# A change to a kernel

A Trainium2 kernel in raw Bass. Each change is traced through the code before it is run; then its result is given, and at the end why.

## The inputs

From the reference program:

~~~python
D_MODEL = 2048
BATCH = 1
SEQ = 256
DEPTH = 1
CONV_CH = 1024
CONV_K = 31
N_HEADS = 8
QK_NOPE = 128
QK_ROPE = 64
V_HEAD = 128
QK_HEAD = QK_NOPE + QK_ROPE
Q_LORA = 768
KV_LORA = 512
ATTN_CH = N_HEADS * V_HEAD
MIX_WIDTH = CONV_CH + ATTN_CH
IN_COLS = 2 * CONV_CH + Q_LORA + KV_LORA + QK_ROPE
ROPE_THETA = 10000.0
Q_BLOCK = 128
D_FF = ((8 * D_MODEL // 3 + 255) // 256) * 256
EPS = 1e-6
MIX_WIDTH_2 = D_MODEL
HEAD_DIM = 128
ATTN_WIDTH = MIX_WIDTH_2 // 2
ATTN_HEADS = ATTN_WIDTH // HEAD_DIM
KV_HEADS = 2
GQA_GROUP = ATTN_HEADS // KV_HEADS
WINDOW = 128
ATTN_BLOCK = 128
GLA_WIDTH = MIX_WIDTH_2 - ATTN_WIDTH
GLA_HEADS = 4
GLA_KEY_WIDTH = GLA_WIDTH // 2
GLA_DK = GLA_KEY_WIDTH // GLA_HEADS
GLA_DV = GLA_WIDTH // GLA_HEADS
GLA_DECAY_RANK = 16
GLA_GATE_NORMALIZER = 16.0
GLA_CHUNK = 64
D_FF_2 = 5632
CONV_WIDTH = 3
NORM_EPS = 1e-6
IN_TOTAL = sum(IN_WIDTHS)
_drawn_inputs = setup_inputs
def setup_inputs(seed=0):
    out = dict(first_inputs(seed))
    for name, value in second_inputs(seed + 1).items():
        if name != "x":
            out[name + "_2"] = value
    return out
def setup_inputs(seed=0):
    import zlib
    import numpy as np
    out = dict(_drawn_inputs(seed))
    spreads = {}
    factors = {'conv_ln_b': 3.958,
     'norm1_g_2': 5.277,
     'attn_q_norm_g_2': 8.0,
     'attn_k_norm_g_2': 8.0,
     'attn_sink_2': 8.0,
     'gla_ba_fwd_2': 7.547,
     'gla_ba_bwd_2': 7.451,
     'gla_out_norm_g_2': 8.0,
     'norm2_g_2': 5.915,
     'conv_b_2': 6.333}
    for name, (base, spread) in spreads.items():
        noise = np.random.default_rng([zlib.crc32(name.encode()), seed]).standard_normal(out[name].shape)
        drawn = base * np.exp(spread * noise) if base else spread * noise
        out[name] = __import__('jax').numpy.asarray(drawn.astype(out[name].dtype))
    for name, factor in factors.items():
        out[name] = (out[name] * factor).astype(out[name].dtype)
    return out
~~~

## The kernel

This version passes the check below. Parts that the changes do not touch are left out, as marked.

~~~python
from contextlib import ExitStack
import numpy as np
import concourse.bass as bass
from concourse import mybir
F32 = mybir.dt.float32
F32R = mybir.dt.float32r
I32 = mybir.dt.int32
ALU = mybir.AluOpType
ACT = mybir.ActivationFunctionType
X = mybir.AxisListType.X
P = 128
SEQ = 256
TOK = SEQ // P
DM = 2048
KD = DM // P
NB = 512
EPS = 1e-6
RING = 4
MASKED = -3.0e38
CONV = 1024
CC = CONV // P
TAPS = 31
HEADS = 8
# ... lines 24 to 26 left out
QC, KVC = QL // P, KVL // P
Z1 = QL + KVL + ROPE
DFF = 5632
FC = DFF // P
FB = DFF // NB
THETA = 10000.0
HD = 128
KVH = 2
GH, DK, DV, RANK, CHUNK = 4, 128, 256, 16, 64
# ... lines 36 to 38 left out
QA, KA, VA, QG, KG, VG, GG, LR = 0, 1024, 1280, 1536, 2048, 2560, 3584, 4608
B2_ORDER = [9, 3, 4, 5, 6, 7, 2, 1, 8, 0]
GLA0, GLA_STEP = 51, 5
# ... lines 42 to 49 stand in the diff
    SHAPES.extend([(kc, width(b)) for b in range(blocks) for kc in tiles])
    return start
IN1_COLS = [(0, 512), (1024, 512), (512, 512), (1536, 512), (2048, 448), (2496, 448), (2944, 448)]
T_IN1 = _phase(7, [2] * 8, lambda b: IN1_COLS[b][1])
# ... lines 54 to 56 left out
T_FF1 = _phase(2 * FB, [2] * 8, lambda b: NB)
DN_TILES = [2] * 20 + [1] * 4
T_DN1 = _phase(4, DN_TILES, lambda b: NB)
T_IN2 = _phase(10, [2] * 8, lambda b: W2)
T_OUT2 = _phase(8, [2] * 4, lambda b: NB)
T_FF2 = _phase(2 * FB, [2] * 8, lambda b: NB)
# ... lines 63 to 67 left out
F_XT1, F_LAT, F_MIX1, F_XT2, F_FF1 = 0, 8, 13, 17, 25
F_XT3 = F_FF1 + 2 * FB
F_MIX2, F_XT4 = F_XT3 + 8, F_XT3 + 16
GAINS = [("pre_mix_norm", KD), ("q_norm", QC), ("kv_norm", KVC), ("conv_b", CC), ("conv_ln_g", CC),
         ("conv_ln_b", CC), ("conv_out_norm", CC), ("attn_out_norm", CC), ("pre_ffn_norm", KD),
         ("norm1_g_2", KD), ("norm2_g_2", KD)]
G_AT, _n = {}, 0
for _name, _k in GAINS:
# ... lines 76 to 81 stand in the diff
        def sb(name, shape, dt=F32):
            return ctx.enter_context(nc.sbuf_tensor(name, shape, dt))
        def overlay(tensors, stay=False):
# ... lines 85 to 93 left out
        x_sb = sb("x_sb", [P, TOK, DM])
# ... lines 95 to 97 left out
        ident = sb("ident", [P, P])
        ones = sb("ones", [P, P])
        gains = sb("gains", [P, G_ROWS])
# ... lines 101 to 109 left out
        invf = sb("invf", [P, 96])
        ss = sb("ss", [P, 64])
        ms = sb("ms", [P, 64])
        rstd = sb("rstd", [P, 64])
# ... lines 114 to 116 left out
        sinkb = sb("sinkb", [P, HEADS])
        decay = sb("decay", [P, 2, GH * NCH])
        y_dn, _, grow_dn = overlay([("y_dn", [P, TOK * DM], F32), ("under_grow", [P, DM], F32), ("grow_dn", [P, DM], F32)])
        hT_hi = sb("hT_hi", [P, KD, SEQ], F32R)
        hT_lo = sb("hT_lo", [P, KD, SEQ], F32R)
        z1, uT, cv, q1, kv1, attn1, qkT, qpeT, att1_s, att1_p, kpe, kpeT = overlay([
# ... lines 123 to 136 left out
        _, y_out = overlay([("under_y", [P, taken], F32), ("y_out", [P, TOK * DM], F32)])
        z2, gb, qT2, kT2, fac, kaT, gqk, gla_g, at_sb = overlay([
# ... lines 139 to 150 left out
        rows, = overlay([("rows", [P, 8, P], F32)])
# ... lines 152 to 155 left out
        ps = ctx.enter_context(nc.psum_tensor("ps", [P, 8, NB], F32))
# ... lines 157 to 163 left out
        hi_ready, lo_ready, tile_used = sem("hi_ready"), sem("lo_ready"), sem("tile_used")
        gemm_free = [sem("gemm_free0"), sem("gemm_free1")]
        tp_ready, tp_hi, tp_free = sem("tp_ready"), sem("tp_hi"), sem("tp_free")
        x_landed, params_landed, late_landed, grow_landed, out_landed = (
            sem("x_landed"), sem("params_landed"), sem("late_landed"), sem("grow_landed"), sem("out_landed"))
        rows_landed = sem("rows_landed")
        ident_ready, consts_ready, masks_ready = sem("ident_ready"), sem("consts_ready"), sem("masks_ready")
        rows_T, gains_ready = sem("rows_T"), sem("gains_ready")
# ... lines 172 to 176 left out
        at_T, at_qk, at_S, at_max, at_exp, at_PT, at_pT, at_PV, at_out = (
# ... lines 178 to 182 left out
        row_sq, row_y, x_new = sem("row_sq"), sem("row_y"), sem("x_new")
# ... lines 184 to 191 left out
        qk_normed, at_sum, half_added = sem("qk_normed"), sem("at_sum"), sem("half_added")
        def chunks(w):
            return w[0].rearrange("(c p) n -> p c n", p=P)
        w_in, w_uq, w_ukv, w_out = chunks(a["w_in"]), chunks(a["w_uq"]), chunks(a["w_ukv"]), chunks(a["w_out"])
        w_gate, w_up, w_down = chunks(a["w_gate"]), chunks(a["w_up"]), chunks(a["w_down"])
        w_in2, w_out2, w_up2, w_down2 = (chunks(a["w_in_2"]), chunks(a["w_out_2"]), chunks(a["w_up_2"]),
# ... lines 198 to 200 left out
        def cols(n, w=NB):
            return bass.ts(n, w)
        def in_sbuf(eng, B, base=0):
            eng.wait_ge(gemm_free[B % 2], base + B // 2 + 1)
# ... lines 205 to 212 left out
        QK_PARTS = [("k", 8, 2, 6, 1), ("qa", 4, 4, 7, 0), ("qb", 0, 4, 9, 0)]
        gb_flat = gb[:].rearrange("p a d n -> p (a d n)")
        ps_flat = ps[:].rearrange("p b n -> p (b n)")
        ss4 = ss[:, 56:64]
        block = ctx.enter_context(nc.Block())
        @block.sync
# ... lines 219 to 224 stand in the diff
                if c0 >= RING:
                    sp.wait_ge(lo_ready, c0 - RING + 1 + step)
                sp.dma_start(raw[:, s, :kc, :width], w[:, k0:k0 + kc, at]).then_inc(raw_landed[s], 16)
            def load_block(c0, step, w, tiles, at):
                k0 = 0
                for n, kc in enumerate(tiles):
                    load(c0 + n, step, w, k0, at)
                    k0 += kc
            def rows_phase(c0, w, tiles):
                T = len(tiles)
# ... lines 235 to 242 stand in the diff
                load_block(T_UKV + 2 * b, 0, w_ukv, [2] * 2, cols(b))
            for half in range(2):
                for n in range(4):
                    for i in range(4):
                        load(T_OUT1 + 16 * half + 4 * n + i, 0, w_out, CC * (1 - half) + 2 * i, cols(n))
# ... lines 248 to 253 left out
            for b, n in enumerate(B2_ORDER):
                load_block(T_IN2 + 8 * b, 0, w_in2, [2] * 8, slice(n * W2, (n + 1) * W2))
            for g in range(16):
# ... lines 257 to 263 stand in the diff
            for n in range(4):
                sp.wait_ge(row_y, 9 + n)
                sp.dma_start(out[0, :, cols(n)].rearrange("(t p) n -> p t n", p=P), x_sb[:, :, cols(n)])\
                  .then_inc(out_landed, 16)
            sp.wait_ge(out_landed, 16 * 4)
# ... lines 269 to 277 left out
        def r_of(tensor, name, lo=0, n=None):
            at, k = R[name]
            return tensor[:, at + lo:at + lo + (k - lo if n is None else n)]
        @block.gpsimd
        def _(pool):
# ... lines 283 to 292 left out
            for at, sign in ((0, 1), (2 * P, 1), (3 * P, -1)):
                step(pool.affine_select(out=masks[:, at:at + P], in_=masks[:, at:at + P], compare_op=ALU.is_ge,
                                        fill=MASKED, base=0, pattern=[[-sign, P]], channel_multiplier=sign))
            for d, (m, c) in enumerate([(-1, 1), (1, -1)]):
                step(pool.affine_select(out=tri[:, d, :], in_=tri[:, d, :], compare_op=ALU.is_ge, fill=0.0,
                                        base=0, pattern=[[c, P]], channel_multiplier=m))
                step(pool.affine_select(out=tri[:, d, 0:CHUNK], in_=tri[:, d, 0:CHUNK], compare_op=ALU.is_ge,
                                        fill=0.0, base=CHUNK - 1, pattern=[[0, CHUNK]], channel_multiplier=-1))
                step(pool.affine_select(out=tri[:, d, CHUNK:P], in_=tri[:, d, CHUNK:P], compare_op=ALU.is_ge,
                                        fill=0.0, base=-CHUNK, pattern=[[0, CHUNK]], channel_multiplier=1))
            step(pool.tensor_copy(gmask[:], tri[:]))
            step(pool.affine_select(out=gmask[:, 1, :], in_=gmask[:, 1, :], compare_op=ALU.is_gt, fill=0.0,
                                    base=0, pattern=[[-1, P]], channel_multiplier=1))
            pool.iota(posf[:, 1, :], pattern=[[P, TOK]], base=0, channel_multiplier=1,
                      allow_small_or_imprecise_dtypes=True).then_inc(masks_ready, 1)
            def conv_pair(g):
                c, base = 4 * g + 2, (TAPS - 1) * g
# ... lines 310 to 324 left out
            def rotate(part):
# ... lines 326 to 328 left out
                x1, x2 = qk[:, :, :, 0:half], qk[:, :, :, half:HD]
# ... lines 330 to 352 left out
        def _(pe):
            def gemm_tile(c0, step, A, k0, banks, start, stop):
                kc, width = SHAPES[c0]
                s = c0 % RING
                pe.wait_ge(lo_ready, c0 + 1 + step)
                for k in range(kc):
                    for t in range(TOK):
                        o = banks(t, width)
                        first, last = start and k == 0, stop and k == kc - 1
                        xh, xl = A[0][:, k0 + k, t * P:(t + 1) * P], A[1][:, k0 + k, t * P:(t + 1) * P]
                        wh, wl = w_hi[:, s, k, :width], w_lo[:, s, k, :width]
                        pe.matmul(o, xh, wh, start=first, stop=False)
                        pe.matmul(o, xh, wl, start=False, stop=False)
                        mm = pe.matmul(o, xl, wh, start=False, stop=last)
                mm.then_inc(tile_used, 1)
            def pair(p):
                return lambda t, width: ps[:, 2 * p + t, :width]
            H = (hT_hi, hT_lo)
            def fill(F, src, n, wait=None):
                if F >= 4:
                    pe.wait_ge(tp_free, F - 3)
                for k in range(2):
                    for t in range(TOK):
                        mm = pe.transpose(ps[:, 4 + F % 4, k * SEQ + t * P:k * SEQ + (t + 1) * P],
                                          src[:, t, (2 * n + k) * P:(2 * n + k + 1) * P], ident[:])
                mm.then_inc(tp_ready, 1)
            def with_fills(c0, F, src, ready, banks):
                for n in range(4):
                    ready(n)
                    fill(F + n, src, n)
                for n in range(8):
                    pe.wait_ge(tp_free, F + n + 1)
                    gemm_tile(c0 + n, 0, H, 2 * n, banks, n == 0, n == 7)
                    if n < 4:
                        ready(n + 4)
# ... lines 388 to 415 stand in the diff
                    pe.wait_ge(tp_free, 8)
                for f in range(2):
# ... lines 418 to 443 left out
            def up_tiles(first, lo, hi):
                for g in range(lo, hi):
# ... lines 446 to 449 left out
                    pe.wait_ge(tp_free, F_LAT + n + 1)
# ... lines 451 to 529 left out
            for g in range(32):
                half, b, i = g // 16, g // 4, g % 4
                if g == 2:
                    pe.wait_ge(conv_tap, TAPS * CC // 2)
                    pe.wait_ge(pool_add, 2 * (TAPS - 1))
                    pe.wait_ge(tp_free, F_MIX1 + 4)
# ... lines 536 to 554 left out
                if g < 4:
                    pe.wait_ge(tp_free, F_MIX1 + i + 1)
# ... lines 557 to 559 left out
            def rows_tiles(c0, step, A, tiles, lo, hi, banks):
                k0 = sum(tiles[:lo])
                for n in range(lo, hi):
                    gemm_tile(c0 + n, step, A, k0, banks, n == 0, n == len(tiles) - 1)
                    k0 += tiles[n]
            def rows_rest(c0, A, tiles):
                T = len(tiles)
# ... lines 567 to 573 stand in the diff
            def ff1_turn(j):
                pe.wait_ge(gemm_free[1], G_FF1 + 1 + j)
                for f in range(2):
                    pe.wait_ge(tp_free, F_FF1 + f - 1 + 2 * j)
# ... lines 578 to 592 left out
            A = (aT_hi, aT_lo)
            pe.wait_ge(gemm_free[0], G_FF1 + FB)
            rows_tiles(T_DN1, 0, A, DN_TILES, 0, 4, pair(0))
            ff1_turn(FB - 1)
            rows_tiles(T_DN1, 0, A, DN_TILES, 4, 20, pair(0))
# ... lines 598 to 604 stand in the diff
                    if n == 0:
                        pe.wait_ge(gemm_free[b % 2], G_IN2 + b // 2)
                    gemm_tile(T_IN2 + g, 0, H, 2 * n, pair(b % 2), n == 0, n == 7)
            in2_tiles(8, 12)
            in_sbuf(pe, 0, G_IN2)
            pe.wait_ge(tp_free, F_XT3 + 8)
# ... lines 611 to 736 left out
            def attn2_S(i):
                g = HEAD_ORDER[i] * KVH // HEADS
                pe.wait_ge(at_qk, HEADS + i // 2 + 1)
                if i == 0:
                    pe.wait_ge(kpe_ready, 5)
                    pe.wait_ge(tp_free, F_MIX2 + 3)
# ... lines 743 to 748 left out
            def attn2_PT(i):
                pe.wait_ge(at_exp, HEADS + i + 1)
                if i == 0:
                    pe.wait_ge(tp_free, F_MIX2 + 4)
# ... lines 753 to 758 left out
            def attn2_PV(i):
                g = HEAD_ORDER[i] * KVH // HEADS
                pe.wait_ge(at_pT, HEADS + i + 1)
                if i >= 1:
                    pe.wait_ge(at_out, HEADS + i)
# ... lines 764 to 769 left out
            def attn2_fill(p):
                pe.wait_ge(at_out, HEADS + 2 * p + 2)
                pe.wait_ge(at_qk, HEADS + min(p + 2, 4))
                pe.wait_ge(tp_free, F_MIX2 + 4 + p)
                for k in range(2):
                    h = HEAD_ORDER[2 * p + k]
                    for t in range(TOK):
# ... lines 777 to 782 stand in the diff
                    gated_fill(80 - MIX_FILL + g)
                if g % 4 == 0 and g // 4 < 4:
# ... lines 785 to 794 left out
                if g < 16:
                    b, i = g // 4, g % 4
                    k0 = CC + 2 * i
                    if g < 4:
                        pe.wait_ge(tp_free, F_MIX2 + i + 1)
                    if i == 0 and b == 1:
                        pe.wait_ge(gemm_free[1], G_FF2)
                    if i == 0 and b >= 2:
                        pe.wait_ge(half_added, b - 1)
# ... lines 804 to 816 stand in the diff
                for c in range(4):
                    for t in range(TOK):
# ... lines 819 to 825 stand in the diff
            ff_tiles(T_FF2 + 8, 0, 1, 4, 8)
            with pe.Fori(1, FB) as j:
                pe.wait_ge(gemm_free[0], G_FF2 + j)
                ff_tiles(T_FF2, 16 * j, 0, 0, 4)
# ... lines 830 to 837 left out
            pe.wait_ge(gemm_free[0], G_FF2 + FB)
            rows_tiles(T_DN2, 0, A, DN_TILES, 0, 4, pair(0))
            pe.wait_ge(ct_free, 2 * FB - 1)
            ff2_turn(FB - 1, 1)
            rows_tiles(T_DN2, 0, A, DN_TILES, 4, 20, pair(0))
            pe.wait_ge(aT_ready, FB)
# ... lines 844 to 846 left out
        def _(act):
            done = [0]
            def split_hi(c0, step):
                kc, width = SHAPES[c0]
                s = c0 % RING
                act.wait_ge(raw_landed[s], landed(c0, step))
                if c0 >= RING:
                    act.wait_ge(tile_used, c0 - RING + 1 + step)
                act.activation(w_hi[:, s, :kc, :width], raw[:, s, :kc, :width], ACT.Copy).then_inc(hi_ready, 1)
            def hi_upto(n):
                for g in range(done[0], n):
                    split_hi(g, 0)
                done[0] = max(done[0], n)
# ... lines 860 to 867 left out
            def fill_hi(F, dst, k, gain=None, bank=None):
                act.wait_ge(tp_ready, F + 1)
                b = 4 + F % 4
                for i in range(2):
                    at = G_AT[gain[0]] + gain[1] + i if gain else None
                    ins = act.activation(dst[:, k + i, :], ps[:, b, i * SEQ:(i + 1) * SEQ], ACT.Copy,
                                         **({"scale": gains[:, at:at + 1]} if gain else {}))
# ... lines 875 to 903 stand in the diff
                hi_upto(n + 1)
            act.wait_ge(x_landed, 16 * TOK)
            for t in range(TOK):
                ins = squares(kv1[:, t, :], x_sb[:, t, :], "x0", t)
            ins.then_inc(sq_done, 1)
            hi_upto(11)
            def scaled(B, gend, dst, name, at, width, func=ACT.Copy, free=True):
                act.wait_ge(tile_used, gend)
# ... lines 912 to 918 left out
            def cu_evac(g):
                for f in range(2):
                    act.wait_ge(cu_ready, 2 * g + f + 1)
                    c = 4 * g + 2 * f
                    act.activation(uT[:, c:c + 2, TAPS - 1:], ps[:, 6 + f, :].rearrange("p (c s) -> p c s", c=2),
                                   ACT.Copy).then_inc(cu_free, 1)
# ... lines 925 to 939 left out
            def z1_block(b):
                act.wait_ge(tile_used, T_IN1 + 8 * (b + 5))
                for t in range(TOK):
                    ins = act.activation(z1[:, t, b * 448:(b + 1) * 448], ps[:, 2 * (b % 2) + t, :448], ACT.Copy,
                                         scale=r_of(rstd, "x0", t, 1))
# ... lines 945 to 1035 left out
            def y_squares(n):
# ... lines 1037 to 1041 left out
                ins.then_inc(row_sq, 1)
# ... lines 1043 to 1045 left out
            def row_squares(c_end, step, n, y):
                act.wait_ge(tile_used, c_end + step)
                for t in range(TOK):
# ... lines 1049 to 1056 stand in the diff
            def with_fills(c0, F, gain):
                hi_upto(c0 + 4)
                for n in range(4):
                    fill_hi(F + n, hT_hi, 2 * n, (gain, 2 * n))
                for n in range(4, 8):
# ... lines 1062 to 1068 stand in the diff
                for t in range(TOK):
                    ins = act.activation(gate_s[:, t, :], ps[:, t, :], ACT.Silu, scale=r_of(rstd, "x1", t, 1))
                ins.then_inc(gemm_free[0], 1)
            def turn_hi(j):
                for f in range(2):
                    act.wait_ge(tp_ready, F_FF1 + f + 1 + 2 * j)
                    act.activation(aT_hi_flat[:, bass.ts(2 * j + f, 2 * SEQ)], ps[:, 4 + f, :], ACT.Copy).then_inc(tp_hi, 1)
# ... lines 1076 to 1089 left out
            act.dma_start(grow_dn[:], a["post_ffn_norm"].to_broadcast([P, DM])).then_inc(grow_landed, 16)
# ... lines 1091 to 1099 left out
            act.wait_ge(row_y, 8)
            for i, name in enumerate(("attn_q_norm_g_2", "attn_k_norm_g_2")):
                act.dma_start(gqk[:, i, :], a[name].to_broadcast([P, HD])).then_inc(late_landed, 16)
            act.dma_start(gla_g[:], a["gla_out_norm_g_2"].to_broadcast([P, DV])).then_inc(late_landed, 16)
            for d, name in enumerate(("fwd", "bwd")):
# ... lines 1105 to 1111 stand in the diff
                act.wait_ge(tile_used, T_IN2 + 8 * (p + 1))
                for t in range(TOK):
                    ins = act.activation(z2[:, t, n * W2:(n + 1) * W2], ps[:, 2 * (p % 2) + t, :W2], ACT.Copy,
                                         scale=r_of(rstd, "x2", t, 1))
# ... lines 1116 to 1122 left out
            act.activation(lrT[0:RANK].rearrange("p d s -> p (d s)"), ps[0:RANK, 4, :], ACT.Copy).then_inc(gl_act, 1)
            hi_upto(T_IN2 + 19)
            z2_block(1)
            act.wait_ge(gl_mm, 2)
            for d in range(2):
# ... lines 1128 to 1134 stand in the diff
            hi_upto(T_IN2 + 31)
            act.wait_ge(gl_mm, 3)
            for d in range(2):
                for i in range(2):
                    ins = act.activation(gb[:, 1, d, i * NB:(i + 1) * NB], ps[:, 4 + 2 * d + i, :], ACT.Copy)
# ... lines 1140 to 1144 left out
            for i in range(2):
                act.activation(qT2[:, 2 * i:2 * i + 2, :], ps[:, 4 + i, :].rearrange("p (h s) -> p h s", h=2), ACT.Copy,
                               scale=float(DK) ** -0.5)
# ... lines 1148 to 1150 left out
            for d in range(2):
# ... lines 1152 to 1158 left out
                act.activation(fac[:, d, 3], dd[1], ACT.Exp, scale=-S16).then_inc(fac_exp, 1)
# ... lines 1160 to 1162 left out
            def part_squares(part):
# ... lines 1164 to 1168 left out
                base = (0, 4, 0)[part]
# ... lines 1170 to 1215 left out
            for g in range(32):
# ... lines 1217 to 1221 left out
                if g % 4 == 2 and g // 4 < 4:
# ... lines 1223 to 1226 left out
                    act.activation(att2_q[:, p % 2].rearrange("p k s -> p (k s)"), ps[:, 4, :], ACT.Copy).then_inc(at_qk, 1)
                if g == 4:
                    part_squares(2)
                if g % 2 == 1:
                    i = (g - 5) // 2
                    if 0 <= i < HEADS:
# ... lines 1233 to 1235 left out
                        act.activation(att2_p[:, i % 2].rearrange("p k s -> p (k s)"), ps[:, 6, :], ACT.Copy).then_inc(at_pT, 1)
# ... lines 1237 to 1250 left out
                if g % 2 == 0 and 0 <= i < HEADS:
# ... lines 1252 to 1254 left out
                    for t in range(TOK):
                        ins = act.activation(z2[:, t, h * HD:(h + 1) * HD],
                                             ps[:, 7, e * SEQ + t * HD:e * SEQ + (t + 1) * HD], ACT.Copy,
                                             scale=asum[:, e, 1, t:t + 1])
                    ins.then_inc(at_out, 1)
# ... lines 1260 to 1268 stand in the diff
                for t in range(TOK):
                    ins = act.activation(raw_s[:, t, :], ps[:, 2 * half + t, :], ACT.Copy, scale=r_of(rstd, "x3", t, 1))
                ins.then_inc(gemm_free[half], 1)
# ... lines 1272 to 1322 left out
        def _(dve):
            done = [0]
            count = [0]
            def split_lo(c0, step):
                kc, width = SHAPES[c0]
# ... lines 1328 to 1331 left out
            def lo_upto(n):
                for g in range(done[0], n):
                    split_lo(g, 0)
                done[0] = max(done[0], n)
# ... lines 1336 to 1342 left out
            def fill_lo(F, hi, lo, k, gain=None):
                dve.wait_ge(tp_hi, F + 1)
                b = 4 + F % 4
                for i in range(2):
                    src = ps[:, b, i * SEQ:(i + 1) * SEQ]
                    h = hi[:, k + i, :].bitcast(F32)
                    if gain:
                        at = G_AT[gain[0]] + gain[1] + i
                        ins = dve.scalar_tensor_tensor(out=lo[:, k + i, :], in0=src, scalar=gains[:, at:at + 1],
                                                       in1=h, op0=ALU.mult, op1=ALU.subtract)
                    else:
                        ins = dve.tensor_tensor(lo[:, k + i, :], src, h, ALU.subtract)
                ins.then_inc(tp_free, 1)
            def mean_sq(name, width, src=None):
                dve.tensor_scalar(r_of(ms, name), r_of(ss, name) if src is None else src, 1.0 / width, EPS, ALU.mult,
                                  ALU.add).then_inc(ms_ready, 1)
# ... lines 1359 to 1361 left out
            for n in range(4):
                if n == 0:
                    dve.wait_ge(gains_ready, 1)
# ... lines 1365 to 1371 left out
            lo_upto(12)
            TWO_PI = 2.0 * np.pi
            C1 = 6.28125
            C2 = float(np.float32(np.round((TWO_PI - C1) * 2 ** 21) / 2 ** 21))
# ... lines 1376 to 1382 stand in the diff
            tt = [trig_t[:, i, :].rearrange("p (t n) -> p t n", t=TOK) for i in range(4)]
            for t in range(TOK):
                dve.tensor_scalar(tt[0][:, t, 0:32], invf[:, 0:32], posf[:, 0, t:t + 1], None, ALU.mult)
                ins = dve.tensor_scalar(tt[0][:, t, 32:96], invf[:, 32:96], posf[:, 1, t:t + 1], None, ALU.mult)
# ... lines 1387 to 1402 left out
            dve.tensor_scalar(tt[2], tt[1], -1.0, float(np.pi / 2), ALU.mult, ALU.add).then_inc(trig_arg, 1)
            tap = [0]
            def taps(n):
# ... lines 1406 to 1449 left out
            def rope(dst, src, half, heads, at, tmp, sem_done):
                x1, x2 = src[:, :, :, 0:half], src[:, :, :, half:2 * half]
# ... lines 1452 to 1531 left out
            def conv_half(n):
                dve.wait_ge(tile_used, T_OUT1 + 16 + 4 * (n + 1))
# ... lines 1534 to 1539 left out
            def times_gain(n):
                dve.wait_ge(row_sq, n + 1)
                y = y_out[:, 2 * n * NB:(2 * n + 2) * NB].rearrange("p (t n) -> p t n", t=TOK)
                dve.tensor_tensor(y, y, grow_out[:, cols(n)].unsqueeze(1).to_broadcast([P, TOK, NB]),
                                  ALU.mult).then_inc(row_y, 1)
            dve.wait_ge(grow_landed, 16)
            for n in range(4):
                lo_upto(T_OUT1 + 16 + 4 * n + 6)
# ... lines 1548 to 1585 stand in the diff
            dve.wait_ge(rstd_ready, r_count("x1"))
            def product(j):
                dve.wait_ge(gemm_free[0], G_FF1 + 1 + j)
                dve.wait_ge(tile_used, T_FF1 + 16 + 16 * j)
                for t in range(TOK):
                    ins = dve.scalar_tensor_tensor(out=prod_s[:, t, :], in0=ps[:, 2 + t, :], scalar=r_of(rstd, "x1", t, 1),
                                                   in1=gate_s[:, t, :], op0=ALU.mult, op1=ALU.mult)
# ... lines 1593 to 1595 left out
            def turn_lo(j):
                for f in range(2):
                    dve.wait_ge(tp_hi, F_FF1 + f + 1 + 2 * j)
                    dve.tensor_tensor(aT_lo_flat[:, bass.ts(2 * j + f, 2 * SEQ)], ps[:, 4 + f, :],
                                      aT_hi_flat[:, bass.ts(2 * j + f, 2 * SEQ)].bitcast(F32),
                                      ALU.subtract).then_inc(tp_free, 1)
# ... lines 1602 to 1609 left out
            product(FB - 1)
            lo_upto(T_DN1 + 7)
            turn_lo(FB - 1)
            lo_upto(T_DN1 + 24)
# ... lines 1614 to 1630 stand in the diff
                    g = gb[:, 0, d, t * NB:(t + 1) * NB]
                    ins = dve.scalar_tensor_tensor(out=g, in0=ps[:, 4 + 2 * d + t, :], scalar=0.0, in1=g,
                                                   op0=ALU.min, op1=ALU.subtract)
# ... lines 1634 to 1683 left out
            def part_norm(part):
                name, h0, n, _, gain = QK_PARTS[part]
# ... lines 1686 to 1730 left out
            def split_rest(F, pair_at, bank):
                dve.wait_ge(tp_hi, F + 1)
                dve.tensor_tensor(hT_lo[:, 2 * pair_at:2 * pair_at + 2, :], ps[:, bank, :].rearrange("p (c s) -> p c s", c=2),
                                  hT_hi[:, 2 * pair_at:2 * pair_at + 2, :].bitcast(F32), ALU.subtract).then_inc(tp_free, 1)
            def half_add(end, b, sem_done):
                dve.wait_ge(tile_used, end)
                x = x_sb[:, :, cols(b)]
                p = 2 * (b % 2)
                dve.tensor_tensor(x, ps[:, p:p + 2, :], x, ALU.add).then_inc(sem_done, 1)
            for g in range(32):
# ... lines 1741 to 1744 left out
                if g % 2 == 1 and 0 <= i < HEADS:
                    e, h = i % 2, HEAD_ORDER[i]
                    dve.wait_ge(at_S, HEADS + i + 1)
                    if i >= 2:
                        dve.wait_ge(at_out, HEADS + i - 1)
# ... lines 1750 to 1765 left out
                if g % 4 == 1 and 0 <= (g - 9) // 4 < 4:
                    p = (g - 9) // 4
                    split_rest(F_MIX2 + 4 + p, PAIR_ORDER[p], 4)
# ... lines 1769 to 1788 stand in the diff
            def taps2(j, half):
                dst = cg if half == 0 else cval
# ... lines 1791 to 1812 left out
            def hidden_lo(j):
                dve.wait_ge(aT_hi_ready, j + 1)
                dve.tensor_tensor(aT_lo_flat[:, bass.ts(j, 4 * SEQ)], cg[:].rearrange("p c s -> p (c s)"),
                                  aT_hi_flat[:, bass.ts(j, 4 * SEQ)].bitcast(F32), ALU.subtract).then_inc(aT_ready, 1)
# ... lines 1817 to 1859 left out
~~~

## The check

Each version is built for the chip and then run in the instruction-level simulator with its race detector on. The run must end, and the outputs must be finite and agree with the reference within bounds. A version can fail by a data race, a semaphore race, a deadlock, NaN or inf, wrong values, a read of memory that it has not written, or a refusal by the build. The simulator fills memory that was never written with NaN and refuses most reads of bytes that still belong to an earlier tile. The race detector takes semaphore waits and drains, with what follows from them, as order. Queue order serves between TensorE's matmuls and transposes, except in the row-tile case below; on another engine it does not order a compute instruction's write after an earlier compute instruction's read, whatever the distance. It also counts as data races, when nothing orders them, two engines on one PSUM bank and 32-partition quadrant, reads included; two matmuls from different row tiles of one tiling mode into one bank and quadrant; and two Pool instructions in which different Q7 cores both read or both write the same 16 partitions, the cores being counted from each operand's start partition. A wait on an engine's compute instruction covers its earlier compute instructions. Most reads of SBUF or PSUM bytes last written under another tensor's name are refused, padding included.

## Change 1, to the kernel above

~~~diff
--- before.py
+++ after.py
@@ -42,8 +42,9 @@
 MIX_FILL = 78
 HEAD_ORDER = [4, 5, 6, 7, 0, 1, 2, 3]
 PAIR_ORDER = [2, 3, 0, 1]
-OUT2_TILES = ([(0, i) for i in range(3)] + [(1, i) for i in range(3)] + [(0, 3), (1, 3)]
-              + [(2, i) for i in range(4)] + [(3, i) for i in range(4)])
+OUT2_TILES = ([(2, i) for i in range(3)] + [(3, i) for i in range(3)] + [(2, 3), (3, 3)]
+              + [(0, i) for i in range(4)] + [(1, i) for i in range(4)])
+XT4_ORDER = [4, 5, 6, 7, 0, 1, 2, 3]
 SHAPES = []
 def _phase(blocks, tiles, width):
     start = len(SHAPES)
@@ -76,6 +77,7 @@
     G_AT[_name] = _n
     _n += _k
 G_ROWS = _n
+SMALL = len(GAINS) - 1 + 9
 def build(nc, a, out):
     ctx = ExitStack()
     with ctx:
@@ -219,6 +221,22 @@
         def _(sp):
             for t in range(TOK):
                 sp.dma_start(x_sb[:, t, :], a["x"][0, t * P:(t + 1) * P, :]).then_inc(x_landed, 16)
+            def small_loads():
+                n = 0
+                for name, k in GAINS[1:]:
+                    sp.dma_start(rows[n:n + k, 0, :], a[name].rearrange("o (c p) -> (o c) p", p=P)).then_inc(params_landed, 16)
+                    n += k
+                taps = a["conv_w"][0].rearrange("k (c p) -> (k c) p", p=P)
+                sp.dma_start(rows[:, 1, :], taps[0:P, :]).then_inc(params_landed, 16)
+                sp.dma_start(rows[0:TAPS * CC - P, 2, :], taps[P:TAPS * CC, :]).then_inc(params_landed, 16)
+                for k in range(3):
+                    sp.dma_start(rows[0:2 * FC, 3 + k, :], a["conv_w_2"][0, k:k + 1, :].rearrange("o (c p) -> (o c) p", p=P))\
+                      .then_inc(params_landed, 16)
+                sp.dma_start(rows[0:2 * FC, 6, :], a["conv_b_2"].rearrange("o (c p) -> (o c) p", p=P)).then_inc(params_landed, 16)
+                sp.dma_start(invf[:], a["inv_freq"].to_broadcast([P, 96])).then_inc(params_landed, 16)
+                sp.dma_start(kpe[:, 0, 0:TOK].bitcast(I32), a["positions"].rearrange("o (t p) -> p (o t)", p=P),
+                             allow_slow_non_contiguous=True).then_inc(params_landed, 16)
+                sp.dma_start(sinkb[:], a["attn_sink_2"].to_broadcast([P, HEADS])).then_inc(params_landed, 16)
             def load(c0, step, w, k0, at):
                 kc, width = SHAPES[c0]
                 s = c0 % RING
@@ -235,8 +253,14 @@
                 load_block(c0, 0, w, tiles, cols(0))
                 with sp.Fori(1, 4) as n:
                     load_block(c0, n * T, w, tiles, cols(n))
+            for n in range(RING):
+                load(T_IN1 + n, 0, w_in, 2 * n, slice(0, NB))
+            small_loads()
+            for n in range(RING, 8):
+                load(T_IN1 + n, 0, w_in, 2 * n, slice(0, NB))
             for b, (n0, width) in enumerate(IN1_COLS):
-                load_block(T_IN1 + 8 * b, 0, w_in, [2] * 8, slice(n0, n0 + width))
+                if b > 0:
+                    load_block(T_IN1 + 8 * b, 0, w_in, [2] * 8, slice(n0, n0 + width))
             for b in range(3):
                 load_block(T_UQ + 3 * b, 0, w_uq, [2] * 3, cols(b))
             for b in range(4):
@@ -257,7 +281,10 @@
                 load(T_OUT2 + g, 0, w_out2, CC + 2 * (g % 4), cols(g // 4))
             for g, (b, i) in enumerate(OUT2_TILES):
                 load(T_OUT2 + 16 + g, 0, w_out2, 2 * PAIR_ORDER[i], cols(b))
-            with sp.Fori(0, FB) as j:
+            for n in range(8):
+                load(T_FF2 + n, 0, w_up2, 2 * XT4_ORDER[n], cols(0))
+            load_block(T_FF2 + 8, 0, w_up2, [2] * 8, cols(FB))
+            with sp.Fori(1, FB) as j:
                 load_block(T_FF2, 16 * j, w_up2, [2] * 8, cols(j))
                 load_block(T_FF2 + 8, 16 * j, w_up2, [2] * 8, cols(j + FB))
             rows_phase(T_DN2, w_down2, DN_TILES)
@@ -388,28 +415,29 @@
                         fill(F + n + 4, src, n + 4)
             pe.wait_ge(ident_ready, 1)
             pe.wait_ge(consts_ready, 1)
-            pe.wait_ge(rows_landed, 16 * len(GAINS))
-            mm = pe.transpose(ps[:, 0, 0:G_ROWS], rows[0:G_ROWS, 0, :], ident[0:G_ROWS, 0:G_ROWS])
-            mm.then_inc(rows_T, 1)
+            pe.wait_ge(rows_landed, 16)
+            pe.transpose(ps[:, 0, 0:KD], rows[0:KD, 7, :], ident[0:KD, 0:KD]).then_inc(rows_T, 1)
             pe.wait_ge(x_landed, 16 * TOK)
-            def x0_ready(n):
-                pass
             for n in range(4):
                 fill(F_XT1 + n, x_sb, n)
-            pe.wait_ge(params_landed, 16 * 9)
-            pe.transpose(ps[:, 2, 0:P], rows[:, 1, :], ident[:])
-            pe.transpose(ps[:, 2, P:TAPS * CC], rows[0:TAPS * CC - P, 2, :],
-                         ident[0:TAPS * CC - P, 0:TAPS * CC - P]).then_inc(rows_T, 1)
-            for n in range(4):
-                mm = pe.transpose(ps[:, 3, n * 2 * FC:(n + 1) * 2 * FC], rows[0:2 * FC, 3 + n, :],
-                                  ident[0:2 * FC, 0:2 * FC])
-            mm.then_inc(rows_T, 1)
-            pe.wait_ge(gains_ready, 3)
+            pe.wait_ge(gains_ready, 1)
             for n in range(8):
                 pe.wait_ge(tp_free, F_XT1 + n + 1)
                 gemm_tile(T_IN1 + n, 0, H, 2 * n, pair(0), n == 0, n == 7)
                 if n < 4:
                     fill(F_XT1 + n + 4, x_sb, n + 4)
+                if n == 4:
+                    pe.wait_ge(params_landed, 16 * SMALL)
+                    k = G_ROWS - KD
+                    pe.transpose(ps[:, 2, NB - k:NB], rows[0:k, 0, :], ident[0:k, 0:k])
+                    pe.transpose(ps[:, 2, 0:P], rows[:, 1, :], ident[:])
+                    pe.transpose(ps[:, 2, P:TAPS * CC], rows[0:TAPS * CC - P, 2, :],
+                                 ident[0:TAPS * CC - P, 0:TAPS * CC - P]).then_inc(rows_T, 1)
+                    for i in range(4):
+                        mm = pe.transpose(ps[:, 3, i * 2 * FC:(i + 1) * 2 * FC], rows[0:2 * FC, 3 + i, :],
+                                          ident[0:2 * FC, 0:2 * FC])
+                    mm.then_inc(rows_T, 1)
+            pe.wait_ge(gains_ready, 3)
             def cu_fills(g):
                 pe.wait_ge(u_ready, g + 1)
                 if g == 0:
@@ -567,7 +595,7 @@
                 with pe.Fori(1, 4) as n:
                     rows_tiles(c0, n * T, A, tiles, 0, T, lambda t, width: ps_flat[:, bass.ts(2 * n + t, NB)])
             def x_ready(base):
-                return lambda n: pe.wait_ge(x_new, base + n // 2 + 1)
+                return lambda n: pe.wait_ge(x_new, base + n + 1)
             def ff_tiles(c0, step, p, lo, hi):
                 for n in range(lo, hi):
                     gemm_tile(c0 + n, step, H, 2 * n, pair(p), n == 0, n == 7)
@@ -598,7 +626,7 @@
             pe.wait_ge(tp_free, F_XT3)
             rows_tiles(T_DN1, 0, A, DN_TILES, 20, 24, pair(0))
             rows_rest(T_DN1, A, DN_TILES)
-            with_fills(T_IN2, F_XT3, x_sb, x_ready(4), pair(0))
+            with_fills(T_IN2, F_XT3, x_sb, x_ready(8), pair(0))
             def in2_tiles(lo, hi):
                 for g in range(lo, hi):
                     b, n = divmod(g, 8)
@@ -777,6 +805,12 @@
                         mm = pe.transpose(ps[:, 4, k * SEQ + t * P:k * SEQ + (t + 1) * P],
                                           z2[:, t, h * HD:(h + 1) * HD], ident[:])
                 mm.then_inc(tp_ready, 1)
+            def x4_fill(n):
+                pe.wait_ge(x_new, 16 + n // 2 + 1)
+                if n == 0:
+                    pe.wait_ge(tp_free, F_XT4)
+                    pe.wait_ge(at_out, 2 * HEADS)
+                fill(F_XT4 + n, x_sb, XT4_ORDER[n])
             pe.wait_ge(gemm_free[0], G_FF2)
             for g in range(32):
                 if g < MIX_FILL + 4 - 80:
@@ -804,13 +838,15 @@
                 else:
                     b, i = OUT2_TILES[g - 16]
                     k0 = 2 * PAIR_ORDER[i]
-                    if b == 0:
+                    if b == 2:
                         pe.wait_ge(tp_free, F_MIX2 + 4 + i + 1)
                     if i == 0:
-                        if b < 2:
-                            pe.wait_ge(half_added, b + 3)
+                        if b >= 2:
+                            pe.wait_ge(half_added, b + 1)
                         else:
-                            pe.wait_ge(x_new, 8 + b - 1)
+                            pe.wait_ge(x_new, 16 + b + 1)
+                if 27 <= g < 31:
+                    x4_fill(g - 27)
                 gemm_tile(T_OUT2 + g, 0, H, k0, pair(b % 2), i == 0, i == 3)
             def ff2_turn(j, half):
                 pe.wait_ge(gemm_free[half], G_FF2 + 1 + j)
@@ -819,7 +855,11 @@
                         mm = pe.transpose(ps[:, 4 + 2 * half + c // 2, (c % 2) * SEQ + t * P:(c % 2) * SEQ + (t + 1) * P],
                                           raw_s[:, t, c * P:(c + 1) * P], ident[:])
                 mm.then_inc(ct_ready, 1)
-            with_fills(T_FF2, F_XT4, x_sb, lambda n: pe.wait_ge(x_new, 12), pair(0))
+            for n in range(8):
+                pe.wait_ge(tp_free, F_XT4 + n + 1)
+                gemm_tile(T_FF2 + n, 0, H, 2 * XT4_ORDER[n], pair(0), n == 0, n == 7)
+                if n < 4:
+                    x4_fill(n + 4)
             ff_tiles(T_FF2 + 8, 0, 1, 0, 4)
             pe.wait_ge(tp_free, F_XT4 + 8)
             ff2_turn(0, 0)
@@ -875,29 +915,15 @@
                 ins.then_inc(tp_hi, 1)
             def squares(out, in_, name, at):
                 return act.activation(out, in_, ACT.Square, accum_out=r_of(ss, name, at, 1))
-            n = 0
-            for name, k in GAINS:
-                act.dma_start(rows[n:n + k, 0, :], a[name].rearrange("o (c p) -> (o c) p", p=P)).then_inc(rows_landed, 16)
-                n += k
-            taps = a["conv_w"][0].rearrange("k (c p) -> (k c) p", p=P)
-            act.dma_start(rows[:, 1, :], taps[0:P, :]).then_inc(params_landed, 16)
-            act.dma_start(rows[0:TAPS * CC - P, 2, :], taps[P:TAPS * CC, :]).then_inc(params_landed, 16)
-            for k in range(3):
-                act.dma_start(rows[0:2 * FC, 3 + k, :], a["conv_w_2"][0, k:k + 1, :].rearrange("o (c p) -> (o c) p", p=P))\
-                   .then_inc(params_landed, 16)
-            act.dma_start(rows[0:2 * FC, 6, :], a["conv_b_2"].rearrange("o (c p) -> (o c) p", p=P)).then_inc(params_landed, 16)
-            act.dma_start(invf[:], a["inv_freq"].to_broadcast([P, 96])).then_inc(params_landed, 16)
-            act.dma_start(kpe[:, 0, 0:TOK].bitcast(I32), a["positions"].rearrange("o (t p) -> p (o t)", p=P),
-                          allow_slow_non_contiguous=True)\
-               .then_inc(params_landed, 16)
-            act.dma_start(sinkb[:], a["attn_sink_2"].to_broadcast([P, HEADS])).then_inc(params_landed, 16)
+            act.dma_start(rows[0:KD, 7, :], a["pre_mix_norm"].rearrange("o (c p) -> (o c) p", p=P)).then_inc(rows_landed, 16)
             act.wait_ge(rows_T, 1)
-            act.activation(gains[:], ps[:, 0, 0:G_ROWS], ACT.Copy).then_inc(gains_ready, 1)
+            act.activation(gains[:, 0:KD], ps[:, 0, 0:KD], ACT.Copy).then_inc(gains_ready, 1)
             act.wait_ge(gains_ready, 1)
             for n in range(8):
                 fill_hi(F_XT1 + n, hT_hi, 2 * n, ("pre_mix_norm", 2 * n))
-                if n == 3:
+                if n == 6:
                     act.wait_ge(rows_T, 2)
+                    act.activation(gains[:, KD:G_ROWS], ps[:, 2, NB - G_ROWS + KD:NB], ACT.Copy)
                     act.activation(convw[:], ps[:, 2, 0:TAPS * CC], ACT.Copy).then_inc(gains_ready, 1)
                     act.wait_ge(rows_T, 3)
                     act.activation(conv2[:].rearrange("p k c -> p (k c)"), ps[:, 3, 0:8 * FC], ACT.Copy).then_inc(gains_ready, 1)
@@ -1049,8 +1075,8 @@
                     ins = act.activation(y[:, bass.ts(2 * n + t, NB)], ps_flat[:, bass.ts(2 * n + t, NB)], ACT.Square,
                                          accum_out=ss4[:, bass.ts(4 * t + n, 1)])
                 ins.then_inc(row_sq, 1)
-            def x_squares(base, junk, name):
-                act.wait_ge(x_new, base + 4)
+            def x_squares(end, junk, name):
+                act.wait_ge(x_new, end)
                 for t in range(TOK):
                     ins = squares(junk(t), x_sb[:, t, :], name, t)
                 ins.then_inc(sq_done, 1)
@@ -1062,7 +1088,7 @@
                     fill_hi(F + n, hT_hi, 2 * n, (gain, 2 * n))
                     hi_upto(c0 + n + 1)
             with_fills(T_FF1, F_XT2, "pre_ffn_norm")
-            x_squares(0, lambda t: y_out[:, t * DM:(t + 1) * DM], "x1")
+            x_squares(8, lambda t: y_out[:, t * DM:(t + 1) * DM], "x1")
             act.wait_ge(rstd_ready, r_count("x1"))
             def silu1(j):
                 act.wait_ge(tile_used, T_FF1 + 8 + 16 * j)
@@ -1105,7 +1131,7 @@
                 act.dma_start(wa2[0:RANK, d, :], a[f"gla_wa2_{name}_2"][0]).then_inc(late_landed, 16)
                 act.dma_start(wa2[RANK:RANK + 1, d, :], a[f"gla_ba_{name}_2"]).then_inc(late_landed, 16)
             with_fills(T_IN2, F_XT3, "norm1_g_2")
-            x_squares(4, lambda t: fac[:, t].rearrange("p a h s -> p (a h s)")[:, 0:DM], "x2")
+            x_squares(16, lambda t: fac[:, t].rearrange("p a h s -> p (a h s)")[:, 0:DM], "x2")
             act.wait_ge(rstd_ready, r_count("x2"))
             def z2_block(p):
                 n = B2_ORDER[p]
@@ -1128,7 +1154,9 @@
                 for t in range(TOK):
                     g = gb[:, 0, d, t * NB:(t + 1) * NB]
                     step(act.activation(g, ps[:, 4 + 2 * d + t, :], ACT.Abs))
+            hi_upto(T_IN2 + 20)
             step(act.activation(gb[:, 0], gb[:, 0], ACT.Exp, scale=-1.0))
+            hi_upto(T_IN2 + 21)
             act.activation(gb[:, 0], gb[:, 0], ACT.Ln, bias=1.0).then_inc(gl_act, 1)
             hi_upto(T_IN2 + 27)
             z2_block(2)
@@ -1260,9 +1288,15 @@
                 if g % 4 == 1 and 0 <= (g - 9) // 4 < 4:
                     p = (g - 9) // 4
                     split_copy(F_MIX2 + 4 + p, PAIR_ORDER[p], 4)
+                if g >= 29:
+                    fill_hi(F_XT4 + g - 29, hT_hi, 2 * XT4_ORDER[g - 29], ("norm2_g_2", 2 * XT4_ORDER[g - 29]))
                 hi_upto(T_OUT2 + g + 1)
-            with_fills(T_FF2, F_XT4, "norm2_g_2")
-            x_squares(8, lambda t: y_out[:, t * DM:(t + 1) * DM], "x3")
+            for n in range(3, 8):
+                if n >= 4:
+                    act.wait_ge(tile_used, T_FF2)
+                fill_hi(F_XT4 + n, hT_hi, 2 * XT4_ORDER[n], ("norm2_g_2", 2 * XT4_ORDER[n]))
+                hi_upto(T_FF2 + n + 1)
+            x_squares(20, lambda t: y_out[:, t * DM:(t + 1) * DM], "x3")
             act.wait_ge(rstd_ready, r_count("x3"))
             def copy2(j, half):
                 act.wait_ge(tile_used, T_FF2 + 8 + 8 * half + 16 * j)
@@ -1376,7 +1410,7 @@
             C3 = float(np.float32(TWO_PI - C1 - C2))
             ROUND = 12582912.0
             PI_IN = 3.1415925
-            dve.wait_ge(params_landed, 16 * 9)
+            dve.wait_ge(params_landed, 16 * SMALL)
             dve.wait_ge(masks_ready, 1)
             dve.wait_ge(gains_ready, 3)
             step(dve.tensor_copy(posf[:, 0, :], kpe[:, 0, 0:TOK].bitcast(I32)))
@@ -1548,38 +1582,37 @@
                 conv_half(n)
                 if n > 0:
                     times_gain(n - 1)
-            def row_scale(base, n, y, grow, scale):
+            def row_scale(base, n, y, grow):
                 dve.wait_ge(row_sq, base + 1 + n)
                 for t in range(TOK):
-                    ins = dve.scalar_tensor_tensor(out=y[:, bass.ts(2 * n + t, NB)], in0=ps_flat[:, bass.ts(2 * n + t, NB)],
-                                                   scalar=r_of(rstd, scale, t, 1) if scale else 1.0,
-                                                   in1=grow[:, cols(n)], op0=ALU.mult, op1=ALU.mult)
+                    ins = dve.tensor_tensor(
+                        y[:, bass.ts(n, 2 * NB)].rearrange("p (k t c) -> p k t c", k=2, t=TOK)[:, :, t, :],
+                        ps_flat[:, bass.ts(2 * n + t, NB)].rearrange("p (k c) -> p k c", k=2),
+                        grow[:, cols(n)].rearrange("p (k c) -> p k c", k=2), ALU.mult)
                 ins.then_inc(row_y, 1)
-            def new_x(name, y, c_next, between=None):
-                if between:
-                    dve.wait_ge(row_sq, 4)
+            def new_x(name, y, c_next, F, gain, between=None):
+                lo_upto(c_next + 2)
                 step(dve.tensor_reduce(r_of(ss, name), ss4.rearrange("p (t n) -> p t n", t=TOK), X, ALU.add))
                 mean_sq(name, DM)
                 if between:
                     between()
-                    dve.wait_ge(row_y, 4)
-                lo_upto(c_next + 1)
                 dve.wait_ge(rstd_ready, r_count(name))
-                for n in range(4):
-                    for t in range(TOK):
-                        ins = dve.scalar_tensor_tensor(out=x_sb[:, t, cols(n)], in0=y[:, bass.ts(2 * n + t, NB)],
-                                                       scalar=r_of(rstd, name, t, 1), in1=x_sb[:, t, cols(n)],
-                                                       op0=ALU.mult, op1=ALU.add)
-                    ins.then_inc(x_new, 1)
-            def with_fills(c0, F, gain):
-                for n in range(4):
-                    fill_lo(F + n, hT_hi, hT_lo, 2 * n, (gain, 2 * n))
-                    lo_upto(c0 + n + 1)
-                for n in range(4, 8):
-                    fill_lo(F + n, hT_hi, hT_lo, 2 * n, (gain, 2 * n))
-                    lo_upto(c0 + n + 1)
-            new_x("out1", y_out, T_FF1, lambda: times_gain(3))
-            with_fills(T_FF1, F_XT2, "pre_ffn_norm")
+                for n in range(10):
+                    if n < 8:
+                        for t in range(TOK):
+                            x = x_sb[:, t, n * 2 * P:(n + 1) * 2 * P]
+                            ins = dve.scalar_tensor_tensor(out=x, in0=y(t, n), scalar=r_of(rstd, name, t, 1), in1=x,
+                                                           op0=ALU.mult, op1=ALU.add)
+                        ins.then_inc(x_new, 1)
+                    if n >= 2:
+                        fill_lo(F + n - 2, hT_hi, hT_lo, 2 * n - 4, (gain, 2 * n - 4))
+                        lo_upto(c_next + min(n, 8))
+            def last_gain():
+                times_gain(3)
+                dve.wait_ge(row_y, 4)
+            dve.wait_ge(row_sq, 4)
+            new_x("out1", lambda t, n: y_out[:, (n - n % 2 + t) * NB + n % 2 * 2 * P:][:, 0:2 * P], T_FF1,
+                  F_XT2, "pre_ffn_norm", last_gain)
             dve.wait_ge(sq_done, 4)
             mean_sq("x1", DM)
             lo_upto(T_FF1 + 16)
@@ -1614,17 +1647,16 @@
             dve.wait_ge(grow_landed, 32)
             with dve.Fori(1, 4) as n:
                 lo_tiles(T_DN1, 24 * n, 0, 3)
-                row_scale(4, n - 1, y_dn, grow_dn, None)
+                row_scale(4, n - 1, y_dn, grow_dn)
                 lo_tiles(T_DN1, 24 * n, 3, 24)
             done[0] = T_IN2
-            row_scale(4, 3, y_dn, grow_dn, None)
+            row_scale(4, 3, y_dn, grow_dn)
             dve.wait_ge(row_y, 8)
             dve.memset(lrT[:], 1.0).then_inc(consts_ready, 1)
-            new_x("dn1", y_dn, T_IN2)
-            with_fills(T_IN2, F_XT3, "norm1_g_2")
+            new_x("dn1", lambda t, n: y_dn[:, (2 * n + t) * 2 * P:(2 * n + t + 1) * 2 * P], T_IN2, F_XT3, "norm1_g_2")
             dve.wait_ge(sq_done, 5)
             mean_sq("x2", DM)
-            lo_upto(T_IN2 + 20)
+            lo_upto(T_IN2 + 21)
             dve.wait_ge(gl_act, 2)
             for d in range(2):
                 for t in range(TOK):
@@ -1769,20 +1801,26 @@
                 if g % 4 == 2 and 1 <= g // 4 <= 4:
                     half_add(T_OUT2 + 4 * (g // 4), g // 4 - 1, half_added)
                 if g == 24:
-                    half_add(T_OUT2 + 23, 0, x_new)
+                    half_add(T_OUT2 + 23, 2, x_new)
                 if g == 26:
-                    half_add(T_OUT2 + 24, 1, x_new)
+                    half_add(T_OUT2 + 24, 3, x_new)
                 if g == 30:
-                    half_add(T_OUT2 + 28, 2, x_new)
+                    half_add(T_OUT2 + 28, 0, x_new)
+                if g >= 29:
+                    fill_lo(F_XT4 + g - 29, hT_hi, hT_lo, 2 * XT4_ORDER[g - 29], ("norm2_g_2", 2 * XT4_ORDER[g - 29]))
                 lo_upto(T_OUT2 + g + 1)
-            half_add(T_OUT2 + 32, 3, x_new)
+            fill_lo(F_XT4 + 3, hT_hi, hT_lo, 2 * XT4_ORDER[3], ("norm2_g_2", 2 * XT4_ORDER[3]))
+            lo_upto(T_FF2 + 1)
+            half_add(T_OUT2 + 32, 1, x_new)
             def row_add(c_end, step_, n, sem_done):
                 dve.wait_ge(tile_used, c_end + step_)
                 for t in range(TOK):
                     ins = dve.tensor_tensor(x_sb[:, t, cols(n)], ps_flat[:, bass.ts(2 * n + t, NB)], x_sb[:, t, cols(n)],
                                             ALU.add)
                 ins.then_inc(sem_done, 1)
-            with_fills(T_FF2, F_XT4, "norm2_g_2")
+            for n in range(4, 8):
+                lo_upto(T_FF2 + n - 1)
+                fill_lo(F_XT4 + n, hT_hi, hT_lo, 2 * XT4_ORDER[n], ("norm2_g_2", 2 * XT4_ORDER[n]))
             dve.wait_ge(sq_done, 10)
             mean_sq("x3", DM)
             lo_upto(T_FF2 + 16)
~~~

### Trace

1. Hunks in the diff's order.
 - `OUT2_TILES` now runs blocks 2, 3, 0, 1; `XT4_ORDER` is new; `SMALL` is new.
 - SP: `small_loads` (`rows`, `invf`, `kpe`, `sinkb`, semaphore `params_landed`), split between T_IN1 tiles 3 and 4; FF2 block 0 unrolled in `XT4_ORDER`.
 - PE start: 16 gain rows to bank 0, the rest to banks 2 and 3 after tile 4; `x_ready` counts per 256 columns; `x4_fill` at g = 27..30; new waits in the OUT2 loop; FF2 opening rewritten.
 - ACT: one gain DMA, split gain copies, `x_squares(end)`, two extra `hi_upto`, early `fill_hi`.
 - DVE: `row_scale` and `y_dn` layout, `new_x` merged with the fills, `half_add` blocks, `fill_lo` order.

2. Startup counts. `SMALL = 11 - 1 + 9 = 19`. `small_loads` issues 10 gains, 2 tap loads, 3 `conv_w_2` rows, `conv_b_2`, `invf`, positions and `sinkb`: 10+2+3+1+3 = 19, so 16·19 is the total, and only a full total is awaited in the printed lines. G_ROWS = 16+6+4+40+48 = 114, so k = 98. Bank 2 receives columns 0:248 (taps) and 414:512 (gains): disjoint, inside 512. `rows` has 8 slots, so slot 7 exists; rows 0:98 of slot 0 are all written by the DMAs.

3. Can the startup block? ACT at n = 6 waits `rows_T` 2, which PE gives after tile 4. Tile 4 needs `hi` 5, done by ACT at n = 4, and its load, issued after `small_loads`. PE fill 6 is issued after tile 2, so ACT reaches n = 6. The DVE startup fill loop is left out in part; the printed head waits only `gains_ready` 1, which now suffices for columns 0:16. PE waits `gains_ready` 3 after the loop, before block 1 takes banks 2 and 3. The copy of `gains[:, KD:]` has no increment, but the next ACT copy has one and covers it. Bank 0 is read by ACT before `gains_ready` 1, which PE awaits before tile 0. This closes.

4. `new_x` counts. Each call now gives 8: out1 reaches 8, dn1 reaches 16, the four half adds reach 20. `x_ready(8)`, `x_squares(8)`, `(16)`, `(20)` fit. Fill n reads columns 256n..256n+255, and `new_x` trip n writes `n * 2 * P:(n + 1) * 2 * P`, the same ones.

5. Layouts. For out1 the offset is `(n - n%2 + t)*512 + (n%2)*256`; n = 5, t = 1 gives 5·512+256, which is block 2, token 1, second half: right. For dn1 `row_scale` stores at n·1024 + k·512 + t·256; `new_x` reads (2m+t)·256 with m = 2n+k, the same address. The ACT square junk for block n lies in the same 1024 words, and `row_sq` is awaited before DVE overwrites. The self wait on `row_y` 8 orders the later read. One PSUM input and one SBUF input is legal for VectorE.

6. Does the lag-2 loop deadlock? Trip m writes x part m, then `fill_lo(m-2)`, then `lo_upto(c_next + min(m, 8))`. At m = 5: `fill_lo(3)` needs fill 3, given x part 3. Tile 4's `hi` needs `fill_hi(4)`, so PE fill 4 after tile 0; tile 0 needs `fill_lo(0)` (m = 2) and `lo` 1: present. At m = 8: `lo` of tile 7 needs `fill_hi(7)`, PE fill 7 after tile 3; tile 3 needs `fill_lo(3)` (m = 5) and `lo` 4 (m = 4), and x part 7 is written. The trip m = 9 finishes fill 7. The initial `lo_upto(c_next + 2)` needs ACT's splits of the phase's first two tiles before `mean_sq`. Would ACT first wait on that mean? The rstd producer is left out; ACT and DVE both wait `rstd_ready` themselves, which points elsewhere. For dn1 ACT waits `row_y` 8, given beforehand.

7. OUT2 order. Block 2 ends at g = 22 and block 3 at 23, block 0 at 27, block 1 at 31; the half adds wait +23, +24, +28, +32. Banks: blocks 2 and 0 use 0–1, blocks 3 and 1 use 2–3. At g = 16 `half_added` 3 frees banks 0–1 from first-half block 2; block 3 needs 4; g = 24 needs `x_new` 17, g = 28 needs 18. All match the increments.

8. `x4_fill`. F_XT4 = 63, so fills go to banks 7, 4, 5, 6. n = 0 waits `tp_free` 63, the last split of bank 4, and `at_out` 16, the last attention output. x parts 4, 5 need 17 (block 2), 6, 7 need 18, 0, 1 need 19, 2, 3 need 20: right. Do the early `fill_hi` writes hit operands still being read? Parts 4..7 are chunks 8..15, read only at g < 16; `tp_ready` comes after those in PE order. Chunks 0..7 are read until g = 31, and ACT waits `tile_used` T_FF2 (= T_OUT2 + 32) from n = 4 on.

9. Bank 0–1 at T_FF2: PE waits only `tp_free` 64, given at g = 29, yet DVE reads those banks for block 0 at g = 30. Is the write ordered? `gemm_tile` waits `lo_ready` T_FF2 + 1, and DVE splits that tile after the g = 30 `half_add`; the wait covers earlier DVE work. Closed. Banks 2–3 at T_FF2 + 8 follow `x_new` 20.

10. FF2 progress: DVE n = 4 does `lo` +3 (ACT has `hi` +4), then `fill_lo(4)`, whose PE fill follows tile 0. n = 7 needs `lo` +6, with `hi` +6 after `fill_hi(5)`. Tiles 6 and 7 wait for DVE's later `lo_upto(T_FF2 + 16)`; the squares do not depend on them. SP's load order and PE's k0 both use `XT4_ORDER`.

11. `hi_upto(T_IN2 + 21)` before Ln needs tile 16 used. PE's turn there is left out; its `lo` is supplied by DVE before DVE waits `gl_act` 2, so no printed line blocks it.

12. Weighing: no fault was met. The riskiest access is the T_FF2 write to banks 0–1, closed by the `lo_ready` wait; the remaining doubt lies in the unprinted PE lines around the gate matmuls. The forecast is a pass.

Verdict before the run: it passes the check (chance of passing: 82 in 100).

### Result

The version passed the check.

## Why change 1 passed

A near version deadlocked:

~~~text
DeadlockException: Deadlock detected!
simulate(): machine quiescent with 53 timeline(s) still parked — deadlock:
  core 0 I-10575: parked on SemWait { wait: SyncWait { sync_type: semaphore, id: 104, ant_name: Some("hi_ready"), wait_mode: sem_ge_imm, wait_value: Some(114), wait_reg: None }, receive_overhead_ns: 7 }
  core 0 I-1404: parked on SemWait { wait: SyncWait { sync_type: semaphore, id: 126, ant_name: Some("ms_ready"), wait_mode: sem_ge_imm, wait_value: Some(7), wait_reg: None }, receive_overhead_ns: 35 }
[cut]
~~~

From that version to this one:

~~~diff
--- before.py
+++ after.py
@@ -1607,5 +1607,5 @@
                     if n >= 2:
                         fill_lo(F + n - 2, hT_hi, hT_lo, 2 * n - 4, (gain, 2 * n - 4))
-                        lo_upto(c_next + n)
+                        lo_upto(c_next + min(n, 8))
             def last_gain():
                 times_gain(3)
~~~

The tightest place is the last trip of `new_x`. Its loop runs to n = 9 so that `fill_lo` can finish two trips behind, while the phase has only eight tiles that ACT splits ahead of the norm. ACT's `with_fills` ends with `hi_upto(c0 + n + 1)` at n = 7, eight tiles. It then runs `x_squares(8, ...)` and stops at `act.wait_ge(rstd_ready, r_count("x1"))`. That statistic needs `mean_sq("x1", DM)`, which DVE issues only after `new_x` returns.

The line `lo_upto(c_next + min(n, 8))` makes the n = 9 call a no-op. In the near version, `lo_upto(c_next + n)` asks there for a ninth tile. The printed loads put T_FF1 at 56 + 9 + 8 + 32 = 105, so tile 113 needs `hi_ready` 105 + 9 = 114, the value in the message. The message names no engine; likely I-10575 is DVE. The other parked wait, `ms_ready` 7, is likely the rstd producer, whose lines are left out, waiting for the x1 mean behind DVE.

The deciding rule is in the code: DVE may not wait for an ACT split that ACT issues only after a result DVE has yet to produce. Elsewhere, the T_FF2 write to banks 0–1 is held by `lo_ready`, which follows the block 0 `half_add`.

On a chip. No chip run of this version is shown, and a pass in the simulator leaves that open.

The trace in hindsight. The forecast was right. Step 6 decided it: it ran the lag-2 loop with `lo_upto(c_next + min(m, 8))` and said of its last trip "The trip m = 9 finishes fill 7", which is true. It did not say that the clamp is what keeps DVE from asking for a ninth tile before the x1 mean, so the tightest point was passed over.

Step 6's remark that the `rstd_ready` waits of ACT and DVE point "elsewhere" for the rstd producer is a guess on left-out lines, and steps 3 and 11 also lean on left-out lines. The pass settles those doubts for the simulator: the startup loop, the rstd producer and the gate matmuls block nothing.

To carry over. When a loop is lengthened so that a lagging stage can drain, check every other index in its extra trips: a prefetch count that runs past the tiles split ahead can wait for a split its partner engine makes only after a later result of this same engine.
